# A change to a kernel

A Trainium2 kernel in Tile for eight cores. Each change is traced through the code before it is run; then its result is given, and at the end why.

## The inputs

From the reference program:

~~~python
D_MODEL = 1024
BATCH = 1
SEQ = 1024
DEPTH = 2
H_DN = 4
DK_DN = 128
DV_DN = 128
DN_CONV = 4
DN_CHUNK = 64
H_FOX = 4
D_FOX = 128
D_DIFF = 64
H_DIFF = D_MODEL // (2 * D_DIFF)
ROPE_THETA = 10000.0
Q_BLOCK = 128
D_FF = 128 * ((8 * D_MODEL // 3 + 127) // 128)
FFN_CONV = 3
EPS = 1e-6
N_EVEN = (DEPTH + 1) // 2
N_ODD = DEPTH // 2
DN_QKV = H_DN * (2 * DK_DN + DV_DN)
EV_SIZES = (DN_QKV, H_DN * DV_DN, H_DN, H_DN, H_FOX * D_FOX, H_FOX * D_FOX, H_FOX * D_FOX, H_FOX)
EV_IN = DN_QKV + H_DN * DV_DN + 2 * H_DN + 3 * H_FOX * D_FOX + H_FOX
OD_IN = 3 * D_MODEL
kernel_name = 'hybrid_deltanet_fox_diffattn_convffn'
_drawn_inputs = setup_float32
def setup_float32(seed: int = 0) -> dict:
    key = jax.random.key(0)
    ks = jax.random.split(key, 20)
    f32 = jnp.float32
    nrm = lambda kk, shape, scale: jax.random.normal(kk, shape, f32) * scale
    dt = jnp.exp(jax.random.uniform(ks[5], (N_EVEN, H_DN), f32, math.log(1e-3), math.log(1e-1)))
    return {
        'x': nrm(ks[0], (BATCH, SEQ, D_MODEL), 1.0),
        'ev_norm_w': 1.0 + nrm(ks[1], (N_EVEN, D_MODEL), 0.02),
        'ev_w_in': nrm(ks[2], (N_EVEN, D_MODEL, EV_IN), D_MODEL ** -0.5),
        'dn_conv_w': nrm(ks[3], (N_EVEN, DN_CONV, DN_QKV), DN_CONV ** -0.5),
        'dn_a_log': jnp.log(jax.random.uniform(ks[4], (N_EVEN, H_DN), f32, 1.0, 16.0)),
        'dn_dt_bias': dt + jnp.log(-jnp.expm1(-dt)),
        'dn_norm_w': 1.0 + nrm(ks[6], (N_EVEN, DV_DN), 0.02),
        'fox_f_bias': 2.0 + nrm(ks[7], (N_EVEN, H_FOX), 0.5),
        'ev_w_out': nrm(ks[8], (N_EVEN, D_MODEL, D_MODEL), D_MODEL ** -0.5),
        'od_norm_w': 1.0 + nrm(ks[9], (N_ODD, D_MODEL), 0.02),
        'od_w_in': nrm(ks[10], (N_ODD, D_MODEL, OD_IN), D_MODEL ** -0.5),
        'diff_lambda': nrm(ks[11], (N_ODD, 4, D_DIFF), 0.1),
        'diff_subln_w': 1.0 + nrm(ks[12], (N_ODD, 2 * D_DIFF), 0.02),
        'od_w_out': nrm(ks[13], (N_ODD, D_MODEL, D_MODEL), D_MODEL ** -0.5),
        'ffn_norm_w': 1.0 + nrm(ks[14], (DEPTH, D_MODEL), 0.02),
        'ffn_w_up': nrm(ks[15], (DEPTH, D_MODEL, 2 * D_FF), D_MODEL ** -0.5),
        'ffn_conv_w': nrm(ks[16], (DEPTH, FFN_CONV, D_FF), FFN_CONV ** -0.5),
        'ffn_conv_b': nrm(ks[17], (DEPTH, D_FF), 0.02),
        'ffn_w_down': nrm(ks[18], (DEPTH, D_FF, D_MODEL), D_FF ** -0.5),
        'final_norm_w': 1.0 + nrm(ks[19], (D_MODEL,), 0.02),
    }
def setup_float32(seed=0):
    import zlib
    import numpy as np
    out = dict(_drawn_inputs(seed))
    spreads = {}
    factors = {'dn_norm_w': 5.028,
     'od_norm_w': 3.233,
     'diff_subln_w': 6.279,
     'ffn_norm_w': 2.696,
     'ffn_conv_b': 4.001,
     'final_norm_w': 2.837}
    for name, (base, spread) in spreads.items():
        noise = np.random.default_rng([zlib.crc32(name.encode()), seed]).standard_normal(out[name].shape)
        drawn = base * np.exp(spread * noise) if base else spread * noise
        out[name] = __import__('jax').numpy.asarray(drawn.astype(out[name].dtype))
    for name, factor in factors.items():
        out[name] = (out[name] * factor).astype(out[name].dtype)
    return out
def setup_inputs():
    return {k: jnp.asarray(v).astype(jnp.bfloat16) for k, v in setup_float32(0).items()}
~~~

## The kernel

This version passes the check below. Parts that the changes do not touch are left out, as marked.

~~~python
import math
import numpy as np
from concourse import bass, mybir
BF = mybir.dt.bfloat16
F16 = mybir.dt.float16
F32 = mybir.dt.float32
ALU = mybir.AluOpType
AF = mybir.ActivationFunctionType
AX = mybir.AxisListType.X
RG = [list(range(8))]
D = 1024
FF = 2816
FC = FF // 8
EPS = 1e-6
NEG = -1.0e9
LAMBDA_INIT = 0.8 - 0.6 * math.exp(-0.3)
DBG = None
def input_shard_spec():
    return {"x": (None, ("core_a", "core_b", "hbm"), None)}
def _bf16(a):
    import ml_dtypes
    return np.ascontiguousarray(a).astype(ml_dtypes.bfloat16)
def _constants():
# ... lines 24 to 43 left out
    cs = np.concatenate([np.tile(np.cos(ang), (4, 1)), np.tile(np.sin(ang), (4, 1))], axis=1)
# ... lines 45 to 50 left out
class _Gate:
    def __init__(self, tc):
        self.tc = tc
    def __call__(self, dma, behind, order_only=False):
        self.tc.add_manual_dep(
            dma.ins,
            behind.ins.name,
            mybir.DependencyInfo(
                mybir.DependencyClass.NoSync if order_only else mybir.DependencyClass.Sync, mybir.DependencyReason.DATA
            ),
            reason="load window",
        )
        return dma
def kernel(tc, ins, outs):
    nc = tc.nc
    out = outs[0]
    V, S, G, T, SY = nc.vector, nc.scalar, nc.gpsimd, nc.tensor, nc.sync
# ... lines 68 to 75 left out
    gate = _Gate(tc)
    from contextlib import ExitStack
    with ExitStack() as st:
        P = st.enter_context(tc.sbuf_pool(name="persist", bufs=1))
        W = st.enter_context(tc.sbuf_pool(name="work", bufs=2))
# ... lines 81 to 83 left out
        PSA = stA.enter_context(tc.psum_pool(name="psuma", bufs=1))
        def psa(name="a", dt=F32, shape=(128, 512)):
            return PSA.tile(list(shape), dt, name=name, tag="a", bufs=4)
        def dump(ap):
            n = ap.free_size()
            dt_ = P.tile([128, n], BF, name="dbgt")
            V.tensor_copy(out=dt_[:], in_=ap)
            SY.dma_start(out=out[0].rearrange("(p a) d -> p (a d)", p=128)[:, 0:n], in_=dt_[:])
        epsd = P.tile([128, 1], F32, name="epsd")
        V.memset(epsd[:], EPS)
        warm_t = P.tile([128, 1], F32, name="warm_t")
        def act_table(func, after):
            n = after.shape[0]
            S.activation(out=warm_t[0:n, :], in_=after, func=func, scale=0.0, bias=epsd[0:n, :])
        def bcast(cc, k, sendt, recvt, **kw):
            cc.remote_dma_broadcast_einops(recvt, sendt, remote_sem=cc.sems[k], **kw)
            cc.wait_inc(cc.sems[k], 16, acquire=[recvt])
        expo = P.tile([128, 2, 8], F32, name="expo")
        V.memset(expo[:, 0, :], -0.5)
        V.memset(expo[:, 1, :], 0.5)
        def power(dst, src, a):
            return G.tensor_tensor(out=dst, in0=src, in1=expo[:, a, 0 : src.free_size()], op=ALU.pow)
        def inv_sqrt(dst, src):
            V.tensor_scalar(out=dst, in0=src, scalar1=EPS, scalar2=None, op0=ALU.add)
            return power(dst, dst, 0)
        def rstd_of(parts, n):
            ss = W.tile([128, 4], F32, name="ss", tag="ss")
            junk = W.tile([128, 512], F16, name="junk", tag="junk", bufs=1)
            for a, ap in enumerate(parts):
                m = ap.free_size()
                S.activation(
                    out=junk[:, 0:m], in_=ap, func=AF.Square, scale=n**-0.5, accum_out=ss[:, a : a + 1]
                )
            if len(parts) == 2:
                V.tensor_tensor(out=ss[:, 0:1], in0=ss[:, 0:1], in1=ss[:, 1:2], op=ALU.add)
            inv_sqrt(ss[:, 3:4], ss[:, 0:1])
            return ss[:, 3:4]
        def norm_t(xap, widx, name, ps):
            r = rstd_of([xap[:, 0:512], xap[:, 512:1024]], D)
            hn = W.tile([128, D], F16, name="hnrow", tag="hnrow", bufs=1)
            hT = W.tile([128, 8, 128], F16, name="hT" + name, tag="hT", bufs=1)
            V.tensor_scalar(out=hn[:, 0:512], in0=xap[:, 0:512], scalar1=r, scalar2=None, op0=ALU.mult)
            S.activation(out=hn[:, 512:1024], in_=xap[:, 512:1024], func=AF.Copy, scale=r)
            for g in range(2):
                p = ps("tp", F16, (128, 4, 128))
                for k in range(4):
                    T.transpose(p[:, k, :], hn[:, 512 * g + 128 * k : 512 * g + 128 * k + 128], ident)
                scale_t(hT, p, widx, 4 * g, 4)
            return hT, hn
        def scale_t(hT, p, widx, k0, n):
            V.tensor_tensor(
                out=hT[:, k0 : k0 + n, :],
                in0=p[:, 0:n, :],
                in1=nw[:, widx, k0 : k0 + n].unsqueeze(2).to_broadcast([128, n, 128]),
                op=ALU.mult,
            )
        def out_proj(steps, wt, pc, widx=None, ps=None, pieces=None):
# ... lines 141 to 150 left out
            rr = W.tile([128, 8, 132], F16, name="rr", tag="rr", bufs=1)
            x16 = W.tile([128, D], F16, name="x16", tag="hnrow", bufs=1)
            hT = W.tile([128, 8, 128], F16, name="hT", tag="hT", bufs=1)
            ss = W.tile([128, 4], F32, name="ss", tag="ss")
            junk = W.tile([128, 512], F16, name="junk", tag="junk", bufs=1)
# ... lines 156 to 178 left out
            def send_rstd(ps, func, behind):
                rs = W.tile([128, 132], F16, name="rs", tag="rs", bufs=1)
# ... lines 181 to 192 left out
        def half_mm(c, grp, wt, pc, count, done):
            for l_, r_ in grp:
                T.matmul(pc[c], lhsT=l_, rhs=wt(r_, c), start=(done[c] == 0), stop=(done[c] == count[c] - 1))
                done[c] += 1
        def gather_hn(cc, hT, ts):
            for g in range(4):
                bcast(cc, g, hT[:, 2 * g : 2 * g + 2, :], ts[g], repeat="R p k f -> S p R k f")
        def hn_tiles(pieces):
            hn = [W.tile([128, 8, 2, 128], F16, name=f"hn{g}", tag=f"hn{g}", bufs=1)[:] for g in range(2)]
            if len(pieces) == 3:
                return hn + [W.tile([128, 8, 4, 128], F16, name="hn2", tag="hn2", bufs=1)[:]]
            tail = W.tile([128, 2, 8, 2, 128], F16, name="hn2", tag="hn2", bufs=1)
            return hn + [tail[:, 0], tail[:, 1]]
        def at_k(hn, k):
            for t in hn:
                if k < t.shape[2]:
                    return t[:, :, k, :]
                k -= t.shape[2]
        def proj(outs_, hn, wfn, ks=range(8)):
            last = None
            for k in ks:
                for c, ap in outs_:
                    last = T.matmul(
                        ap, lhsT=wfn(k), rhs=at_k(hn, k)[:, 4 * c : 4 * c + 4, :], start=(k == 0), stop=(k == 7)
                    )
            return last
        def warm(p, n, src):
            for _ in range(n):
                T.matmul(p, lhsT=ident, rhs=src, start=True, stop=True)
        xb = L0.tile([128, 3 + D], BF, name="xb", tag="pad", bufs=2)[:, 0:D]
        SY.dma_start(out=xb, in_=ins["x"][0])
        c16 = P.tile([128, 1280], F16, name="c16")
# ... lines 225 to 227 left out
        nw = P.tile([128, 4, 8], BF, name="nw")
        SY.dma_start(out=nw[:, 0, :], in_=ins["ev_norm_w"][0].rearrange("(k p) -> p k", p=128))
        evw = ins["ev_w_in"][0].rearrange("(k p) c -> p k c", p=128)
        w12 = L0.tile([128, 8, 12], BF, name="w12")
        SY.dma_start(out=w12[:, :, 0:8], in_=evw[:, :, 2048:2056])
        SY.dma_start(out=w12[:, :, 8:12], in_=evw[:, :, 3592:3596])
        brow = L0.tile([128, 12], BF, name="brow")
# ... lines 235 to 237 left out
        wqkv = L0.tile([128, 8, 3, 128], BF, name="wqkv")
        def load_qkv(a):
            return SY.dma_start(
                out=wqkv[:, :, a, :], in_=evw[:, :, bass.ds(head * 128 + half * 2056 + 512 * a, 128)]
            )
        cbf = P.tile([128, 512], BF, name="cbf")
        idbf, neg_incl, neg_qk, onesbf = (cbf[:, 128 * a : 128 * a + 128] for a in range(4))
        SY.dma_start(out=cbf[:], in_=cbf_d[:, :])
        c32 = P.tile([128, 384], F32, name="c32")
# ... lines 247 to 249 left out
        cwt = L0.tile([128, 3, 4], BF, name="cwt")
# ... lines 251 to 254 left out
        alog = L0.tile([128, 4], BF, name="alog")
        SY.dma_start(out=alog[:], in_=ins["dn_a_log"][0].partition_broadcast(128))
        x32 = P.tile([128, D], F32, name="x32")
        hT0, hrow = norm_t(xb, 0, "0", psa)
        hn = hn_tiles((2, 2, 2, 2))
        gall = L0.tile([128, 8, 12], F32, name="gall")
        with tc.collective(replica_groups=RG, shared_outs=[*hn, gall[:]], sems=5) as cc:
# ... lines 262 to 266 left out
            gt = L0.tile([128, 3, 12], F32, name="gt")
            V.tensor_tensor(out=gt[:, 0, :], in0=pg[:], in1=brow[:], op=ALU.add)
            V.tensor_scalar(out=gt[:, 0, 0:4], in0=gt[:, 0, 0:4], scalar1=-1.0, scalar2=None, op0=ALU.mult)
            V.tensor_scalar(out=gt[:, 0, 8:12], in0=gt[:, 0, 8:12], scalar1=-1.0, scalar2=None, op0=ALU.mult)
# ... lines 271 to 273 left out
        V.tensor_copy(out=x32[:], in_=xb)
        def ld(**kw):
            return gate(SY.dma_start(**kw), gs_i)
        gate(load_qkv(0), gs_i)
        ld(out=c16[:, 128:1280], in_=c16_d[:, 128:1280])
        gate(load_qkv(2), gs_i)
        wz = L0.tile([128, 8, 512], BF, name="wz")
        ld(out=wz[:], in_=evw[:, :, 1536:2048])
        dnw = L0.tile([128, 128], BF, name="dnw")
        ld(out=dnw[:], in_=ins["dn_norm_w"][0].partition_broadcast(128))
        for a, nm_ in ((1, "ffn_norm_w"), (2, "od_norm_w"), (3, "ffn_norm_w")):
            ld(out=nw[:, a, :], in_=ins[nm_][a // 3 if a != 2 else 0].rearrange("(k p) -> p k", p=128))
        def load_wout(src, behind):
            t = P.tile([128, 8, D], BF, name="wout", tag="wout")
            s = src.rearrange("(k p) n -> p k n", p=128)
            for g in range(2):
                gate(SY.dma_start(out=t[:, 4 * g : 4 * g + 4, :], in_=s[:, 4 * g : 4 * g + 4, :]), behind)
            return t
        def load_wup(i, behind):
            t = P.tile([128, 8, 2, FC], BF, name="wup", tag="wup")
            src = ins["ffn_w_up"][i].rearrange("(k p) c -> p k c", p=128)
            for g in range(2):
                gate(SY.dma_start(out=t[:, :, g, :], in_=src[:, :, bass.ds(pid * FC + g * FF, FC)]), behind)
            return t
        def load_ffn_small(i, behind):
            cw = W.tile([128, 3, 4], BF, name="fcw", tag="fcw")
            src = ins["ffn_conv_w"][i].rearrange("t c -> c t")
            cb = ins["ffn_conv_b"][i].unsqueeze(1)
            for t in range(3):
                n = 128 if t < 2 else 96
                gate(SY.dma_start(out=cw[0:n, t, 0:3], in_=src[bass.ds(pid * FC + t * 128, n), :]), behind)
                gate(SY.dma_start(out=cw[0:n, t, 3:4], in_=cb[bass.ds(pid * FC + t * 128, n), :]), behind)
            return cw
        def load_wdown(i, behind):
            t = P.tile([128, 8, 3, D], BF, name="wdown", tag="wdown")
            src = ins["ffn_w_down"][i].rearrange("(r q) n -> q r n", r=8)
            for a in range(3):
                n = 128 if a < 2 else 96
                for g in range(2):
                    gate(
                        SY.dma_start(
                            out=t[0:n, 4 * g : 4 * g + 4, a, :], in_=src[128 * a : 128 * a + n, 4 * g : 4 * g + 4]
                        ),
                        behind,
                    )
            return t
# ... lines 320 to 324 left out
        osend = L0.tile([128, 8, 128], F16, name="osend")
        orx = L0.tile([128, 8, 128], F16, name="orx")
        kcol = gt[:, 1, 0:1]
        def gate_col(A, a):
            t = A.tile([128, 8], F32, name=f"gate{a}")
            V.tensor_copy(out=t[:], in_=gall[:, :, bass.ds(head + 4 * a, 1)].squeeze(2))
            return t
        def proj_v(dst, hn, wfn, ps, rr=None):
            for g in range(2):
                p = ps("pv", F32, (128, 4, 128))
                for b in range(4):
                    for k in range(8):
                        T.matmul(
                            p[:, b, :], lhsT=at_k(hn, k)[:, 4 * g + b, :], rhs=wfn(k), start=(k == 0), stop=(k == 7)
                        )
                if rr is None:
                    S.activation(out=dst[:, 4 * g : 4 * g + 4, :], in_=p[:], func=AF.Copy)
                else:
                    for b in range(4):
                        S.activation(
                            out=dst[:, 4 * g + b, :], in_=p[:, b, :], func=AF.Copy, scale=rr[:, 4 * g + b : 4 * g + b + 1]
                        )
        zs = L0.tile([128, 4, 128], F16, name="zs")
        def z_gate(A, ps, behind=None):
            pz = ps("pz")
            for k in range(8):
                T.matmul(pz[:], lhsT=hT0[:, k, :], rhs=wz[:, k, :], start=(k == 0), stop=(k == 7))
            zt = A.tile([128, 512], F32, name="zt")
            S.activation(out=zt[:], in_=pz[:], func=AF.Tanh, scale=0.5)
            first = V.scalar_tensor_tensor(
                out=zs[:].rearrange("p a b -> p (a b)"), in0=zt[:], scalar=1.0, in1=pz[:], op0=ALU.add, op1=ALU.mult
            )
            if behind is not None:
                gate(first, behind, order_only=True)
            V.scalar_tensor_tensor(
                out=zs[:], in0=zs[:], scalar=0.5, in1=dnw[:].unsqueeze(1).to_broadcast([128, 4, 128]), op0=ALU.mult, op1=ALU.mult
            )
        def deltanet():
            with ExitStack() as sa:
                A = sa.enter_context(tc.sbuf_pool(name="dn", bufs=1))
                PS0 = sa.enter_context(tc.psum_pool(name="psumd", bufs=1))
                def psc(name="c", dt=F32, shape=(128, 512)):
                    return PS0.tile(list(shape), dt, name=name, tag="c", bufs=2)
                def pse(name="e", dt=F32, shape=(128, 512)):
                    return PS0.tile(list(shape), dt, name=name, tag="e", bufs=3)
                def psf(name="f", dt=F32, shape=(128, 512)):
                    return PS0.tile(list(shape), dt, name=name, tag="f", bufs=3)
                gbeta = gate_col(A, 0)
                gdt = gate_col(A, 1)
                pk_ = [psf(f"pdn{c}") for c in range(2)]
                proj([(0, pk_[0][:]), (1, pk_[1][:])], hn, lambda k: wqkv[:, k, 1, :])
                cwf = A.tile([128, 3, 4], F32, name="cwf")
                V.tensor_copy(out=cwf[:], in_=cwt[:])
                dg = A.tile([128, 3, 4, 128], BF, name="dg", tag="dg")
                def diag(a, behind=None):
                    for t in range(4):
                        d_ = V.tensor_scalar(
                            out=dg[:, a, t, :], in0=idbf, scalar1=cwf[:, a, t : t + 1], scalar2=0.5, op0=ALU.mult, op1=ALU.mult
                        )
                        if behind is not None:
                            gate(d_, behind, order_only=True)
                def silu_half(dst, p):
                    th = A.tile([128, 512], F32, name="th", tag="th", bufs=2)
                    S.activation(out=th[:], in_=p, func=AF.Tanh)
                    return V.scalar_tensor_tensor(out=dst, in0=th[:], scalar=1.0, in1=p, op0=ALU.add, op1=ALU.mult)
                conv_mm = {}
                def conv_silu(a, p, norm, hook=None):
                    pad = A.tile([128, 3 + D], F16, name=f"pad{a}", tag="pad", bufs=2)
                    V.memset(pad[:, 0:3], 0.0)
                    sil = A.tile([128, D], F16, name=f"sil{a}")
                    for c in range(2):
                        sl = slice(512 * c, 512 * c + 512)
                        S.activation(out=pad[:, 3 + 512 * c : 515 + 512 * c], in_=p[c][:], func=AF.Copy)
                        pc = psf("pconv")
                        for t in range(4):
                            conv_mm[a, c] = T.matmul(
# ... lines 401 to 406 left out
                        if hook:
                            hook(c)
                        silu_half(sil[:, sl], pc[:])
                        if norm is not None:
                            sq = A.tile([128, 512], BF, name="sq", tag="sq", bufs=2)
                            V.tensor_tensor(out=sq[:], in0=sil[:, sl], in1=sil[:, sl], op=ALU.mult)
                            pn = pse("pn", F32, (128, 4))
                            for b in range(4):
                                T.matmul(
# ... lines 416 to 421 left out
                            V.tensor_scalar(
                                out=norm[:, 0, 4 * c : 4 * c + 4], in0=pn[:], scalar1=EPS, scalar2=None, op0=ALU.add
                            )
                            if a == 1:
                                cs4 = slice(4 * c, 4 * c + 4)
                                V.reciprocal(out=ecol[:, 4, cs4], in_=norm[:, 0, cs4])
                                V.tensor_tensor(out=ecol[:, 4, cs4], in0=ecol[:, 4, cs4], in1=ecol[:, 3, cs4], op=ALU.mult)
                    return sil
                Zps = {}
                def fill_zp(l):
                    Zps[l] = A.tile([128, 8, 128], F16, name=f"Zp{l}", tag="Zp", bufs=4)
                    G.tensor_copy(out=Zps[l][:], in_=ident.unsqueeze(1).to_broadcast([128, 8, 128]))
                for l in range(1, 5):
                    fill_zp(l)
                act_table(AF.Tanh, kcol)
                diag(1)
                ea = A.tile([128, 4], F32, name="ea")
                S.activation(out=ea[:], in_=alog[:], func=AF.Exp)
                ecol = A.tile([128, 6, 8], F32, name="ecol")
                S.activation(out=ecol[:, 3, :], in_=gbeta[:], func=AF.Exp)
                nk = A.tile([128, 3, 8], F32, name="nk")
                nq = A.tile([128, 1, 8], F32, name="nq")
                col = A.tile([128, 4, 8], F32, name="col")
                hl = A.tile([128, 2, 8], F16, name="hl")
                hl_i = []
                E = [A.tile([128, 4, 128], F16, name=f"E{g}") for g in range(2)]
# ... lines 448 to 484 left out
                def front(c):
                    if c == 0:
                        gate_sums()
                    else:
                        for g in range(2):
                            decay(E[g], g, neg_incl)
                kT = conv_silu(1, pk_, nk, front)
                AT = A.tile([128, 8, 128], F16, name="AT")
                Kbg = A.tile([128, 8, 256], F16, name="Kbg")
                KDQ = A.tile([128, 8, 256], F16, name="KDQ")
                for g in range(2):
# ... lines 496 to 500 left out
                    if g == 1:
                        kk = A.tile([128, 4, 128], F16, name="kk")
# ... lines 503 to 512 left out
                X = A.tile([128, 8, 128], F16, name="X")
                XT = A.tile([128, 8, 128], F16, name="XT")
                zp_i = {}
                def level(l):
                    s = 1 << l
                    ATls = A.tile([128, 8, 128], F16, name="ATl", tag="ATl", bufs=4)
# ... lines 519 to 525 left out
                    for g in range(2):
# ... lines 527 to 534 left out
                        def ev(t, odd):
                            return t[:, bs, :].rearrange("p b (n two s) -> p (b n) two s", two=2, s=s)[:, :, odd, :]
                        def ev1(t, b, odd):
                            return t[:, 4 * g + b, :].rearrange("p (n two s) -> p n two s", two=2, s=s)[:, :, odd, :]
# ... lines 539 to 556 left out
                        for b in range(4):
                            T.matmul(
                                px[:, 1, 64 * b : 64 * b + 64],
                                lhsT=Zp[:, 4 * g + b, :],
                                rhs=ev1(XT, b, 1),
                                start=True,
                                stop=True,
                            )
                        if l < 6:
                            S.activation(out=ev(X, 0), in_=px[:, 0, :].rearrange("p (bn s) -> p bn s", s=s), func=AF.Copy)
                        S.activation(out=ev(XT, 1), in_=px[:, 1, :].rearrange("p (bn s) -> p bn s", s=s), func=AF.Copy)
                for l in range(7):
                    level(l)
                    if l in (1, 2):
                        fill_zp(l + 4)
                for a, src in ((0, col[:, 0, :]), (1, col[:, 2, :]), (2, col[:, 1, :])):
                    S.activation(out=ecol[:, a, :], in_=src, func=AF.Exp)
                QgT = A.tile([128, 8, 128], F16, name="QgT")
                def k_part(g):
                    bs = slice(4 * g, 4 * g + 4)
                    p = pse("tpk", F16, (128, 4, 128))
                    for b in range(4):
                        T.transpose(p[:, b, :], kT[:, 512 * g + 128 * b : 512 * g + 128 * b + 128], ident)
                    for dst, a in ((Kbg, 0), (KDQ, 1)):
                        V.tensor_tensor(
                            out=dst[:, bs, 0:128], in0=p[:], in1=ecol[:, a, bs].unsqueeze(2).to_broadcast([128, 4, 128]), op=ALU.mult
                        )
                def v_part(g):
                    bs = slice(4 * g, 4 * g + 4)
                    p = pse("tpv", F16, (128, 4, 128))
                    for b in range(4):
                        T.transpose(p[:, b, :], vT[:, 512 * g + 128 * b : 512 * g + 128 * b + 128], ident)
                    V.tensor_tensor(
                        out=Kbg[:, bs, 128:256], in0=p[:], in1=nk[:, 2, bs].unsqueeze(2).to_broadcast([128, 4, 128]), op=ALU.mult
                    )
                def qk_part(g):
                    bs = slice(4 * g, 4 * g + 4)
                    V.tensor_tensor(
                        out=QgT[:, bs, :],
                        in0=qT[:, 512 * g : 512 * g + 512].rearrange("p (b c) -> p b c", b=4),
                        in1=eqs[g][:],
                        op=ALU.mult,
                    )
                    pq = pse("pqk", F32, (128, 4, 128))
                    for b in range(4):
                        sl = slice(512 * g + 128 * b, 512 * g + 128 * b + 128)
                        T.matmul(pq[:, b, :], lhsT=kT[:, sl], rhs=qT[:, sl], start=True, stop=True)
                    V.tensor_tensor(out=KDQ[:, bs, 128:256], in0=pq[:], in1=Er[g][:], op=ALU.mult)
                for a in (1, 2):
                    power(nk[:, a, :], nk[:, 0, :], a - 1)
                for dst, a in ((1, 1), (5, 3)):
                    e_ = V.tensor_tensor(out=ecol[:, dst, :], in0=ecol[:, a, :], in1=nk[:, 1, :], op=ALU.mult)
                    gate(e_, zp_i[1], order_only=True)
                for g in range(2):
                    k_part(g)
                eqs = [A.tile([128, 4, 128], F16, name=f"eq{g}") for g in range(2)]
                Er = [A.tile([128, 4, 128], F16, name=f"Er{g}") for g in range(2)]
                for g in range(2):
                    decay(eqs[g][:], g)
                    G.tensor_tensor(
                        out=Er[g][:], in0=E[g][:], in1=nk[:, 1, 4 * g : 4 * g + 4].unsqueeze(2).to_broadcast([128, 4, 128]), op=ALU.mult
                    )
                diag(0, hl_i[0])
                diag(2, hl_i[0])
                for a in (0, 2):
                    p = [psf(f"pdn{c}") for c in range(2)]
                    for c in range(2):
                        proj([(c, p[c][:])], hn, lambda k: wqkv[:, k, a, :])
                    if a == 0:
                        qT = conv_silu(0, p, nq)
                        for g in range(2):
                            qk_part(g)
                    else:
                        vT = conv_silu(2, p, None)
                        for g in range(2):
                            v_part(g)
                WU = A.tile([128, 8, 256], F16, name="WU")
                MT = A.tile([128, 8, 128], F16, name="MT")
                PT = A.tile([128, 8, 128], F16, name="PT")
                for g in range(4):
                    p = psc("pwu", F32, (128, 2, 256))
                    for b in range(2):
                        T.matmul(p[:, b, 0:256], lhsT=XT[:, 2 * g + b, :], rhs=Kbg[:, 2 * g + b, :], start=True, stop=True)
                    bs = slice(2 * g, 2 * g + 2)
                    if g % 2:
                        V.tensor_tensor(
                            out=WU[:, bs, :], in0=p[:], in1=ecol[:, 5, bs].unsqueeze(2).to_broadcast([128, 2, 256]), op=ALU.mult
                        )
                    else:
                        for b in range(2):
                            S.activation(
                                out=WU[:, 2 * g + b, :], in_=p[:, b, :], func=AF.Copy, scale=ecol[:, 5, 2 * g + b : 2 * g + b + 1]
                            )
                    p2 = pse("pmp", F32, (128, 2, 256))
                    for b in range(2):
                        T.matmul(p2[:, b, :], lhsT=WU[:, 2 * g + b, 0:128], rhs=KDQ[:, 2 * g + b, :], start=True, stop=True)
                    S.activation(out=MT[:, bs, :], in_=p2[:, :, 0:128], func=AF.Copy, scale=-1.0)
                    V.tensor_tensor(out=PT[:, bs, :], in0=QgT[:, bs, :], in1=p2[:, :, 128:256], op=ALU.subtract)
                S16 = A.tile([128, 8, 128], F16, name="S16")
                S32 = A.tile([128, 2, 128], F32, name="S32")
                sq = A.tile([128, 128], F16, name="osq", tag="osq", bufs=2)
                so = A.tile([128, 3, 8], F32, name="so")
                po = [pse("po", F32, (128, 4, 128)) for _ in range(2)]
                for b in range(8):
                    o_ = po[b // 4][:, b % 4, :]
                    if b < 7:
                        p = psc("pst", F32, (128, 128))
                        T.matmul(p[:], lhsT=KDQ[:, b, 0:128], rhs=WU[:, b, 128:256], start=True, stop=(b == 0))
                        if b > 0:
                            T.matmul(p[:], lhsT=MT[:, b, :], rhs=S16[:, b, :], start=False, stop=True)
                            V.scalar_tensor_tensor(
                                out=S16[:, b + 1, :], in0=S32[:, b % 2, :], scalar=ecol[:, 2, b : b + 1], in1=p[:], op0=ALU.mult, op1=ALU.add
                            )
                            upd = V.scalar_tensor_tensor(
                                out=S32[:, (b + 1) % 2, :], in0=S32[:, b % 2, :], scalar=ecol[:, 2, b : b + 1], in1=p[:], op0=ALU.mult, op1=ALU.add
                            )
                        else:
                            V.tensor_copy(out=S16[:, 1, :], in_=p[:])
                            S.activation(out=S32[:, 1, :], in_=p[:], func=AF.Copy)
                    if b > 0:
                        T.matmul(o_, lhsT=PT[:, b, :], rhs=S16[:, b, :], start=True, stop=False)
                    T.matmul(o_, lhsT=KDQ[:, b, 128:256], rhs=WU[:, b, 128:256], start=(b == 0), stop=True)
                    S.activation(out=sq[:], in_=o_, func=AF.Square, scale=128.0**-0.5, accum_out=so[:, 0, b : b + 1])
                    if b in (4, 6, 7):
                        bs = {4: slice(0, 4), 6: slice(4, 6), 7: slice(6, 8)}[b]
                        gate(
                            V.scalar_tensor_tensor(
                                out=so[:, 1, bs], in0=nq[:, 0, bs], scalar=128.0 * EPS, in1=so[:, 0, bs], op0=ALU.mult, op1=ALU.add
                            ),
                            upd,
                            order_only=True,
                        )
                        power(so[:, 2, bs], so[:, 1, bs], 0)
                z_gate(A, psf, upd)
                for b0, n in ((0, 4), (4, 2), (6, 2)):
                    bs = slice(b0, b0 + n)
                    gate(
                        V.tensor_tensor(
                            out=osend[:, bs, :],
                            in0=po[b0 // 4][:, b0 % 4 : b0 % 4 + n, :],
                            in1=so[:, 2, bs].unsqueeze(2).to_broadcast([128, n, 128]),
                            op=ALU.mult,
                        ),
                        upd,
                        order_only=True,
                    )
        def fox():
            with ExitStack() as sa:
                A = sa.enter_context(tc.sbuf_pool(name="fox", bufs=1))
                PS0 = sa.enter_context(tc.psum_pool(name="psumx", bufs=1))
                def psf(name="f", dt=F32, shape=(128, 512)):
                    return PS0.tile(list(shape), dt, name=name, tag="f", bufs=4)
                def pst0(name="t", dt=F32, shape=(128, 512)):
                    return PS0.tile(list(shape), dt, name=name, tag="t", bufs=2)
                def pso(name="o", dt=F32, shape=(128, 128)):
                    return PS0.tile(list(shape), dt, name=name, tag="o", bufs=2)
                glf = gate_col(A, 2)
                act_table(AF.Exp, kcol)
                kfT = A.tile([128, D], F16, name="kfT")
                qfT = A.tile([128, D], F16, name="qfT")
                for a, dst, sc in ((1, kfT, 1.0), (0, qfT, 128.0 ** -0.5)):
                    pp = [psf("pqk") for _ in range(2)]
                    proj([(c, pp[c][:]) for c in range(2)], hn, lambda k: wqkv[:, k, a, :])
                    for c in range(2):
                        S.activation(out=dst[:, 512 * c : 512 * c + 512], in_=pp[c][:], func=AF.Copy, scale=sc)
                ex = A.tile([128, 8], F32, name="ex")
                V.memset(ex[:, 0:1], 0.0)
                for b in range(7):
                    V.tensor_tensor(out=ex[:, b + 1 : b + 2], in0=ex[:, b : b + 1], in1=glf[:, b : b + 1], op=ALU.add)
                pcs = psf("pcf", F32, (128, 8))
                T.matmul(pcs[:], lhsT=ucum, rhs=glf[:], start=True, stop=False)
                T.matmul(pcs[:], lhsT=ones32, rhs=ex[:], start=False, stop=True)
                ccol = A.tile([128, 8], F32, name="ccol")
                V.tensor_copy(out=ccol[:], in_=pcs[:])
                crow = A.tile([128, 8, 128], F32, name="crow")
                for g in range(2):
                    p = psf("prow", F32, (128, 4, 128))
                    for b in range(4):
                        T.matmul(
                            p[:, b, :],
                            lhsT=ccol[:, 4 * g + b : 4 * g + b + 1].to_broadcast([128, 128]),
                            rhs=id32,
                            start=True,
                            stop=True,
                        )
                    S.activation(out=crow[:, 4 * g : 4 * g + 4, :], in_=p[:], func=AF.Copy)
                vf = A.tile([128, 8, 128], F16, name="vf")
                proj_v(vf, hn, lambda k: wqkv[:, k, 2, :], psf)
                crowf = crow[:].rearrange("p a b -> p (a b)")
                mx = A.tile([128, 8, 2], F32, name="mx")
                nm = A.tile([128, 8], F32, name="nm")
                den = A.tile([128, 2, 8], F32, name="den")
                for i in range(7, -1, -1):
                    N = 128 * (i + 1)
                    qs = qfT[:, 128 * i : 128 * i + 128]
                    nch = (N + 511) // 512
                    scr = A.tile([128, D], F32, name="scr", tag="scr", bufs=2)
                    for ch in range(nch):
                        n0, n1 = 512 * ch, min(512 * ch + 512, N)
                        n = n1 - n0
                        p = psf("pmx")
                        T.matmul(p[:, 0:n], lhsT=qs, rhs=kfT[:, n0:n1], start=True, stop=(n1 != N))
                        if n1 == N:
                            T.matmul(p[:, n - 128 : n], lhsT=idbf, rhs=neg_qk, start=False, stop=True)
                        V.tensor_tensor_reduce(
                            out=scr[:, n0:n1],
                            in0=p[:, 0:n],
                            in1=crowf[:, n0:n1],
                            scale=1.0,
                            scalar=-3.0e38,
                            op0=ALU.subtract,
                            op1=ALU.max,
                            accum_out=mx[:, i, ch : ch + 1],
# ... lines 770 to 773 left out
                    PF = A.tile([128, D], F16, name="PF", tag="PF", bufs=2)
# ... lines 775 to 782 left out
                    PFT = A.tile([128, 8, 128], F16, name="PFT", tag="PFT", bufs=2)
                    S.activation(out=PFT[:, 0 : i + 1, :], in_=pt[:, 0 : i + 1, :], func=AF.Copy)
                    p = pso("pof")
                    for j in range(i + 1):
                        T.matmul(p[:], lhsT=vf[:, j, :], rhs=PFT[:, j, :], start=(j == 0), stop=(j == i))
                    S.activation(out=osend[:, i, :], in_=p[:], func=AF.Copy)
                    if i == 4:
                        z_gate(A, psf)
        with tc.If(half == 0) as cmp:
            deltanet()
        with cmp.Else():
            fox()
        with tc.collective(replica_groups=RG, shared_outs=[orx[:]], sems=1) as cc:
            bcast(cc, 0, osend[:], orx[:], rearrange="R p S f -> S p R f")
        if DBG == "osend":
            dump(osend[:].rearrange("p a b -> p (a b)")); return
        PS1 = st.enter_context(tc.psum_pool(name="psum1", bufs=1))
        def pss(name="s", dt=F32, shape=(128, 512)):
            return PS1.tile(list(shape), dt, name=name, tag="s", bufs=5)
        def pst(name="t", dt=F32, shape=(128, 512)):
            return PS1.tile(list(shape), dt, name=name, tag="t", bufs=3)
        oh = orx[:].rearrange("p (h e) f -> p h e f", e=2)
        warm(pss("warm")[:], 6, osend[:, 4:8, :])
        og = L0.tile([128, 4, 128], F16, name="og")
        V.tensor_tensor(out=og[:], in0=zs[:], in1=oh[:, :, 0, :], op=ALU.mult)
        ogT = L0.tile([128, 4, 128], F16, name="ogT")
        p = pst("pog", F16, (128, 4, 128))
        for h in range(4):
            T.transpose(p[:, h, :], og[:, h, :], ident)
        V.tensor_copy(out=ogT[:], in_=p[:])
        def wo0(r, c):
            return wout0[:, r, 512 * c : 512 * c + 512]
        gof = [(oh[:, h, 1, :], 4 + h) for h in range(4)]
        gdn = [(ogT[:, h, :], h) for h in range(4)]
        hnrr = out_proj(
            [(0, gof), (1, gof), (0, gdn), (1, gdn)], wo0, [pst("pout")[:], pst("pout")[:]], widx=1, ps=pss, pieces=(2, 2, 4)
        )
        if DBG == "x1":
            dump(x32[:]); return
        def ffn(i, wup, cw, wdown, hnrr, on_gather=None, widx=None):
            fst = ExitStack()
            FP = fst.enter_context(tc.sbuf_pool(name=f"ffn{i}", bufs=2))
            cf = FP.tile([128, 3, 4], F32, name="fcf", tag="fcf")
# ... lines 826 to 830 left out
            hr = [FP.tile([128, 8, 128], F16, name=f"hr{t}", tag=f"hr{t}", bufs=1) for t in range(3)]
            gact = []
            pgs = [[pss("pgate") for _ in range(2)] for _ in range(2)] + [[pss("pgate"), pst("pgate")]]
            def gate_mm(t, ks):
                return proj(
                    [(c, pgs[t][c][0 : tm[t], :]) for c in range(2)],
                    hn,
                    lambda k: wup[:, k, 0, 128 * t : 128 * t + tm[t]],
                    ks=ks,
                )
            for g in range(2):
                for t in range(3):
                    behind = gate_mm(t, range(2 * g, 2 * g + 2))
            if on_gather:
                on_gather(behind)
            send_rstd(pst, AF.Silu, behind)
            for t in range(3):
                gate_mm(t, range(4, 8))
            with tc.collective(replica_groups=RG, shared_outs=[h[:] for h in hr], sems=3) as cc:
                for t in range(3):
                    m = tm[t]
                    gp = FP.tile([128, 2 + D], F16, name="gp", tag="gp")
                    V.memset(gp[:, 0:2], 0.0)
                    a2 = FP.tile([128, D], F16, name="a2", tag="a2")
# ... lines 855 to 861 left out
                    S.activation(
                        out=a2[0:m, :], in_=gp[0:m, 2 : 2 + D], func=AF.Identity, scale=cf[0:m, t, 2:3], bias=cf[0:m, t, 3:4]
                    )
                    t1 = FP.tile([128, D], F16, name="t1", tag="t1")
                    t0 = FP.tile([128, D], F16, name="t0", tag="t0")
                    S.activation(out=t1[0:m, :], in_=gp[0:m, 1 : 1 + D], func=AF.Copy, scale=cf[0:m, t, 1:2])
                    V.tensor_scalar(out=t0[0:m, :], in0=gp[0:m, 0:D], scalar1=cf[0:m, t, 0:1], scalar2=None, op0=ALU.mult)
                    V.tensor_tensor(out=t1[0:m, :], in0=t1[0:m, :], in1=a2[0:m, :], op=ALU.add)
                    V.tensor_tensor(out=t1[0:m, :], in0=t1[0:m, :], in1=t0[0:m, :], op=ALU.add)
                    ga = FP.tile([128, D], F16, name=f"ga{t}", tag=f"ga{t}", bufs=1)
                    S.activation(out=ga[0:m, :], in_=t1[0:m, :], func=AF.Silu)
# ... lines 873 to 876 left out
                for t in range(3):
                    m = tm[t]
                    hm = FP.tile([128, 8, 128], F16, name="hm", tag="hm")
                    if t == 2:
                        V.memset(hm[96:128, :, :], 0.0)
                    for c in range(2):
                        p = pst("pval") if t == 0 else pss("pval")
                        proj(
                            [(c, p[0:m, :])],
# ... lines 886 to 907 left out
        MID = st.enter_context(tc.sbuf_pool(name="mid", bufs=1))
        wat = MID.tile([128, 8, 3, 128], BF, name="wat")
        odw = ins["od_w_in"][0].rearrange("(k p) c -> p k c", p=128)
        cs = MID.tile([128, 2048], F16, name="cs")
        lamv = MID.tile([128, 4, 64], BF, name="lamv")
        subw = MID.tile([128, 2], BF, name="subw")
        finw = MID.tile([128, D], BF, name="finw")
        wout1 = None
        def load_mid(behind):
            nonlocal wout1
            for a in (1, 0, 2):
                gate(SY.dma_start(out=wat[:, :, a, :], in_=odw[:, :, bass.ds(pid * 128 + D * a, 128)]), behind)
            gate(SY.dma_start(out=cs[:], in_=cs_d[:, :]), behind)
            gate(SY.dma_start(out=lamv[:], in_=ins["diff_lambda"][0].partition_broadcast(128)), behind)
            gate(SY.dma_start(out=subw[:, 0:1], in_=ins["diff_subln_w"][0].unsqueeze(1)), behind)
            gate(SY.dma_start(out=finw[:], in_=ins["final_norm_w"][:].partition_broadcast(128)), behind)
            wout1 = load_wout(ins["od_w_out"][0], behind)
# ... lines 925 to 930 left out
        fins = [L1.tile([128, D], F16, name=f"rope{a}") for a in range(2)]
# ... lines 932 to 940 left out
        csr = L1.tile([128, 2, 8, 128], F16, name="csr")
# ... lines 942 to 946 left out
        for a in (1, 0):
            fin = fins[a]
            raw = L1.tile([128, D], F16, name="raw", tag="raw", bufs=2)
            tt = L1.tile([128, D], F16, name="ropet", tag="ropet", bufs=2)
# ... lines 951 to 964 left out
        prd = L1.tile([128, 2, 64], F32, name="prd")
        lv = lamv[:].rearrange("p (a two) d -> p a two d", two=2)
        gate(V.tensor_tensor(out=prd[:], in0=lv[:, :, 0, :], in1=lv[:, :, 1, :], op=ALU.mult), roped)
        lam = L1.tile([128, 4], F32, name="lam")
        V.tensor_reduce(out=lam[:, 0:2], in_=prd[:], axis=AX, op=ALU.add)
        S.activation(out=lam[:, 0:2], in_=lam[:, 0:2], func=AF.Exp)
        V.tensor_tensor(out=lam[:, 2:3], in0=lam[:, 1:2], in1=lam[:, 0:1], op=ALU.subtract)
        V.tensor_scalar(out=lam[:, 2:3], in0=lam[:, 2:3], scalar1=-LAMBDA_INIT, scalar2=None, op0=ALU.add)
        subf = L1.tile([128, 1], F32, name="subf")
        gate(V.tensor_scalar(out=subf[:], in0=subw[:, 0:1], scalar1=1.0 - LAMBDA_INIT, scalar2=None, op0=ALU.mult), roped)
        kT2, qT2 = qk2
        v2 = L1.tile([128, 8, 128], F16, name="v2")
        rcol = L1.tile([128, 8], F32, name="rcol")
        V.tensor_copy(out=rcol[:], in_=rr[:, :, 128])
# ... lines 979 to 981 left out
        orc = L1.tile([128, 8, 128], F16, name="orc")
        oall = L1.tile([128, 8, 128], F32, name="oall")
        mx2 = L1.tile([128, 8, 2, 2], F32, name="mx2")
        rat = L1.tile([128, 8], F32, name="rat")
        nm2 = L1.tile([128, 8, 2], F32, name="nm2")
        dn2 = L1.tile([128, 8, 2, 2], F32, name="dn2")
        V.memset(dn2[:], 0.0)
        ds2 = L1.tile([128, 8, 2], F32, name="ds2")
        rd2 = L1.tile([128, 8, 2], F32, name="rd2")
        sso = L1.tile([128, 3, 8], F32, name="sso")
        for i in range(7, -1, -1):
            qs = slice(128 * i, 128 * i + 128)
            N = 128 * (i + 1)
            nch = (N + 511) // 512
            E = L1.tile([128, 2, D], F16, name="E", tag="E", bufs=2)
# ... lines 997 to 1046 left out
            PdT = L1.tile([128, 8, 128], F16, name="PdT", tag="PdT", bufs=2)
# ... lines 1048 to 1054 left out
            osq = L1.tile([128, 128], F16, name="osq", tag="osq", bufs=2)
            S.activation(out=osq[:], in_=po2[:], func=AF.Square, scale=rd2[:, i, 0:1], accum_out=sso[:, 0, i : i + 1])
            V.tensor_scalar(out=oall[:, i, :], in0=po2[:], scalar1=rd2[:, i, 0:1], scalar2=None, op0=ALU.mult)
        V.tensor_scalar(out=sso[:, 1, :], in0=sso[:, 0, :], scalar1=1.0 / 128, scalar2=None, op0=ALU.mult)
        inv_sqrt(sso[:, 2, :], sso[:, 1, :])
        on = L1.tile([128, 8, 128], F16, name="on")
        onT = L1.tile([128, 8, 128], F16, name="onT")
# ... lines 1062 to 1092 left out
        yo = W.tile([128, D], BF, name="yo", tag="hnrow", bufs=1)
        fo = out[0].rearrange("(r p) d -> p r d", p=128)
        ygs = [W.tile([128, 8, 256], BF, name=f"yg{g}", tag=f"hn{g}", bufs=1)[:] for g in range(2)]
        tail = W.tile([128, 2, 8, 256], BF, name="yg2", tag="hn2", bufs=1)
# ... lines 1097 to 1107 left out
~~~

## The check

Each version is built for the chip and then run in the instruction-level simulator with its race detector on. The run must end, and the outputs must be finite and agree with the reference within bounds. A version can fail by a data race, a semaphore race, a deadlock, NaN or inf, wrong values, a read of memory that it has not written, or a refusal by the build. The simulator fills memory that was never written with NaN and refuses most reads of bytes that still belong to an earlier tile. Tile gives a tile its slot at its first write; tiles of one tag take their slots in the order in which the code first writes them, while other ready work may be reordered; a deadlock over slots is found when the kernel is built.

## Change 1, to the kernel above

~~~diff
--- before.py
+++ after.py
@@ -345,10 +345,14 @@
                             out=dst[:, 4 * g + b, :], in_=p[:, b, :], func=AF.Copy, scale=rr[:, 4 * g + b : 4 * g + b + 1]
                         )
         zs = L0.tile([128, 4, 128], F16, name="zs")
-        def z_gate(A, ps, behind=None):
+        def z_gate(A, ps, behind=None, pe_behind=None):
+            dnh = A.tile([128, 128], F16, name="dnh")
+            G.tensor_scalar(out=dnh[:], in0=dnw[:], scalar1=0.5, scalar2=None, op0=ALU.mult)
             pz = ps("pz")
             for k in range(8):
-                T.matmul(pz[:], lhsT=hT0[:, k, :], rhs=wz[:, k, :], start=(k == 0), stop=(k == 7))
+                mm = T.matmul(pz[:], lhsT=hT0[:, k, :], rhs=wz[:, k, :], start=(k == 0), stop=(k == 7))
+                if pe_behind is not None:
+                    gate(mm, pe_behind, order_only=True)
             zt = A.tile([128, 512], F32, name="zt")
             S.activation(out=zt[:], in_=pz[:], func=AF.Tanh, scale=0.5)
             first = V.scalar_tensor_tensor(
@@ -356,9 +360,7 @@
             )
             if behind is not None:
                 gate(first, behind, order_only=True)
-            V.scalar_tensor_tensor(
-                out=zs[:], in0=zs[:], scalar=0.5, in1=dnw[:].unsqueeze(1).to_broadcast([128, 4, 128]), op0=ALU.mult, op1=ALU.mult
-            )
+            G.tensor_tensor(out=zs[:], in0=zs[:], in1=dnh[:].unsqueeze(1).to_broadcast([128, 4, 128]), op=ALU.mult)
         def deltanet():
             with ExitStack() as sa:
                 A = sa.enter_context(tc.sbuf_pool(name="dn", bufs=1))
@@ -633,43 +635,51 @@
                 WU = A.tile([128, 8, 256], F16, name="WU")
                 MT = A.tile([128, 8, 128], F16, name="MT")
                 PT = A.tile([128, 8, 128], F16, name="PT")
-                for g in range(4):
-                    p = psc("pwu", F32, (128, 2, 256))
-                    for b in range(2):
-                        T.matmul(p[:, b, 0:256], lhsT=XT[:, 2 * g + b, :], rhs=Kbg[:, 2 * g + b, :], start=True, stop=True)
-                    bs = slice(2 * g, 2 * g + 2)
-                    if g % 2:
-                        V.tensor_tensor(
-                            out=WU[:, bs, :], in0=p[:], in1=ecol[:, 5, bs].unsqueeze(2).to_broadcast([128, 2, 256]), op=ALU.mult
-                        )
-                    else:
+                for g in range(2):
+                    bs = slice(4 * g, 4 * g + 4)
+                    for part in range(2):
+                        sl = slice(128 * part, 128 * part + 128)
+                        p = psc("pwu", F32, (128, 4, 128))
+                        for b in range(4):
+                            T.matmul(p[:, b, :], lhsT=XT[:, 4 * g + b, :], rhs=Kbg[:, 4 * g + b, sl], start=True, stop=True)
+                        if part == 1:
+                            V.tensor_tensor(
+                                out=WU[:, bs, sl], in0=p[:], in1=ecol[:, 5, bs].unsqueeze(2).to_broadcast([128, 4, 128]), op=ALU.mult
+                            )
+                        else:
+                            for b in range(4):
+                                S.activation(
+                                    out=WU[:, 4 * g + b, sl], in_=p[:, b, :], func=AF.Copy, scale=ecol[:, 5, 4 * g + b : 4 * g + b + 1]
+                                )
+                    for h in range(2):
+                        bs = slice(4 * g + 2 * h, 4 * g + 2 * h + 2)
+                        p2 = pse("pmp", F32, (128, 2, 256))
                         for b in range(2):
-                            S.activation(
-                                out=WU[:, 2 * g + b, :], in_=p[:, b, :], func=AF.Copy, scale=ecol[:, 5, 2 * g + b : 2 * g + b + 1]
-                            )
-                    p2 = pse("pmp", F32, (128, 2, 256))
-                    for b in range(2):
-                        T.matmul(p2[:, b, :], lhsT=WU[:, 2 * g + b, 0:128], rhs=KDQ[:, 2 * g + b, :], start=True, stop=True)
-                    S.activation(out=MT[:, bs, :], in_=p2[:, :, 0:128], func=AF.Copy, scale=-1.0)
-                    V.tensor_tensor(out=PT[:, bs, :], in0=QgT[:, bs, :], in1=p2[:, :, 128:256], op=ALU.subtract)
+                            bb = 4 * g + 2 * h + b
+                            T.matmul(p2[:, b, :], lhsT=WU[:, bb, 0:128], rhs=KDQ[:, bb, :], start=True, stop=True)
+                        S.activation(out=MT[:, bs, :], in_=p2[:, :, 0:128], func=AF.Copy, scale=-1.0)
+                        V.tensor_tensor(out=PT[:, bs, :], in0=QgT[:, bs, :], in1=p2[:, :, 128:256], op=ALU.subtract)
                 S16 = A.tile([128, 8, 128], F16, name="S16")
                 S32 = A.tile([128, 2, 128], F32, name="S32")
                 sq = A.tile([128, 128], F16, name="osq", tag="osq", bufs=2)
                 so = A.tile([128, 3, 8], F32, name="so")
+                pst_mm = None
                 po = [pse("po", F32, (128, 4, 128)) for _ in range(2)]
                 for b in range(8):
                     o_ = po[b // 4][:, b % 4, :]
                     if b < 7:
                         p = psc("pst", F32, (128, 128))
-                        T.matmul(p[:], lhsT=KDQ[:, b, 0:128], rhs=WU[:, b, 128:256], start=True, stop=(b == 0))
+                        mm = T.matmul(p[:], lhsT=KDQ[:, b, 0:128], rhs=WU[:, b, 128:256], start=True, stop=(b == 0))
+                        pst_mm = mm if b == 1 else pst_mm
                         if b > 0:
                             T.matmul(p[:], lhsT=MT[:, b, :], rhs=S16[:, b, :], start=False, stop=True)
-                            V.scalar_tensor_tensor(
+                            upd = V.scalar_tensor_tensor(
                                 out=S16[:, b + 1, :], in0=S32[:, b % 2, :], scalar=ecol[:, 2, b : b + 1], in1=p[:], op0=ALU.mult, op1=ALU.add
                             )
-                            upd = V.scalar_tensor_tensor(
-                                out=S32[:, (b + 1) % 2, :], in0=S32[:, b % 2, :], scalar=ecol[:, 2, b : b + 1], in1=p[:], op0=ALU.mult, op1=ALU.add
-                            )
+                            if b < 6:
+                                V.scalar_tensor_tensor(
+                                    out=S32[:, (b + 1) % 2, :], in0=S32[:, b % 2, :], scalar=ecol[:, 2, b : b + 1], in1=p[:], op0=ALU.mult, op1=ALU.add
+                                )
                         else:
                             V.tensor_copy(out=S16[:, 1, :], in_=p[:])
                             S.activation(out=S32[:, 1, :], in_=p[:], func=AF.Copy)
@@ -687,7 +697,8 @@
                             order_only=True,
                         )
                         power(so[:, 2, bs], so[:, 1, bs], 0)
-                z_gate(A, psf, upd)
+                z_gate(A, psf, upd, pst_mm)
+                warm(psf("warm")[:], 8, S16[:, 0:4, :])
                 for b0, n in ((0, 4), (4, 2), (6, 2)):
                     bs = slice(b0, b0 + n)
                     gate(
@@ -802,7 +813,6 @@
         def pst(name="t", dt=F32, shape=(128, 512)):
             return PS1.tile(list(shape), dt, name=name, tag="t", bufs=3)
         oh = orx[:].rearrange("p (h e) f -> p h e f", e=2)
-        warm(pss("warm")[:], 6, osend[:, 4:8, :])
         og = L0.tile([128, 4, 128], F16, name="og")
         V.tensor_tensor(out=og[:], in0=zs[:], in1=oh[:, :, 0, :], op=ALU.mult)
         ogT = L0.tile([128, 4, 128], F16, name="ogT")
~~~

### Trace

1. Hunks in order.
   - `z_gate` gains `pe_behind`, a new tile `dnh` (F16, 256 bytes per partition) in pool `A`, a GpSimd `tensor_scalar`, and order-only edges on the eight `pz` matmuls.
   - Its closing vector instruction becomes a GpSimd `tensor_tensor` on `zs`.
   - The `WU` loop becomes two groups of four blocks split by column half. Tag "c" serves `pwu`, tag "e" serves `pmp`.
   - The state loop records `pst_mm` at b == 1, moves `upd` to the `S16` update, and skips the last `S32` update.
   - After `z_gate`, `warm(psf("warm")[:], 8, S16[:, 0:4, :])` is added: tag "f", reading `S16`.
   - The old `warm(pss("warm")[:], 6, osend[:, 4:8, :])` is removed: tag "s".

2. Are the new GpSimd operands legal? `G.tensor_scalar(out=dnh[:], in0=dnw[:], scalar1=0.5...)` reads bf16 `dnw` in SBUF and writes fp16 SBUF. The second, `G.tensor_tensor(out=zs[:], in0=zs[:], in1=dnh...)`, has both inputs and its output in SBUF at 4 x 128 elements. The Trainium skill page on PSUM forbids GpSimd any PSUM operand, and none is there: `pz` is read only by `S.activation` and by `first` on the vector engine. Arithmetic: `zs` = (tanh + 1) * pz, then times 0.5 * dnw, as before apart from one fp16 rounding of `dnh`.

3. Who writes `dnw` and `dnh` before those reads? `dnw` is loaded by `ld(out=dnw[:], ...)` in the outer code; `dnh` is written whole by the `G.tensor_scalar` further above its use. The product on Pool reads what the vector engine wrote in `zs`; Tile tracks that access across engines and places the semaphore. `fox` also calls `z_gate(A, psf)`, with `pe_behind` None, once at i == 4; `dnh` then lives in the "fox" pool.

4. Does the `WU` loop cover every block? For g = 0, part = 0: `p` is [128, 4, 128] fp32, 512 words, one 2 KiB bank. Four matmuls take `XT` 0 to 3 and `Kbg[..., 0:128]`; four activations write `WU[:, 0..3, 0:128]`, scaled by column 5. For part = 1 the vector instruction writes `WU[:, 0:4, 128:256]`. For g = 1 the blocks are 4 to 7, so all 8 x 256 columns are written. Each matmul has start=True and stop=True on disjoint columns and nothing accumulates across them, so a bit clear over the bank costs nothing.

5. Does `pmp` read written bytes? g = 0, h = 1: `bb` = 2 and 3, reading `WU[:, bb, 0:128]`, written in part 0, against `KDQ[:, bb, :]`. `p2` fills 2 x 256 fp32, one bank. `MT` and `PT` get `bs` = 2:4; at g = 1, h = 1 they get 6:8. Four trips cover 0 to 7.

6. Could tags "c", "e" and "f" deadlock? Their bank counts are 2 + 3 + 3 = 8, unchanged. Four `pwu` tiles rotate in two slots, each evacuated by instructions depending only on itself and `ecol`. `pmp` uses "e" before the two `po` tiles, and no later "e" tile is written. In "f", `pz` and then "warm" follow the `pdn`/`pconv` tiles, all consumed by `conv_silu`, though part of that function is left out. The order-only edge puts the `pz` matmuls behind the b == 1 state matmul, which was traced earlier and does not depend on `pz`. No cycle appears.

7. Is the skipped `S32` update needed? At b = 1 the update writes `S32[:, 0]` from `S32[:, 1]`. At b = 5 it writes `S32[:, 0]`, which b = 6 reads for `S16[:, 7, :]`. At b = 6 the old code wrote `S32[:, 1]`, which b = 7 never reads because of `if b < 7`. The omission is harmless. `upd` is set first at b = 1 and used first at b = 4.

8. Is every byte of `S16[:, 0:4, :]` written before the new `warm`? The tile is allocated by `S16 = A.tile([128, 8, 128], F16, name="S16")`, with its own name in a bufs=1 pool. Run the loop:
   - b = 0: `V.tensor_copy(out=S16[:, 1, :], in_=p[:])`.
   - b = 1: `S16[:, b + 1, :]` writes index 2.
   - b = 2: index 3. b = 6: index 7.
   - b = 7: no write.

   The written indices are 1 to 7. No line writes index 0. The recurrence never notices, since both matmul reads, `rhs=S16[:, b, :]`, sit under `if b > 0`. The slice 0:4 takes indices 0, 1, 2, 3.

9. Could an unseen line fill index 0? From the allocation of `S16` to the `warm` call, the code is printed whole; no memset or copy to index 0 stands there. The helper `warm` is also printed: `T.matmul(p, lhsT=ident, rhs=src, start=True, stop=True)` eight times, each streaming all 512 columns, so columns 0 to 127 come from bytes this tile never wrote. They are fresh NaN or an earlier tenant's leftovers. That the "warm" bank has no reader does not cancel the read itself.

10. Does this path run? `deltanet()` lies under `tc.If(half == 0)`, the branch for the DeltaNet cores, with no data condition inside it. The call is unconditional there, so the read occurs under any schedule.

11. Does removing the old `warm` take away a needed wait? It read `osend` and wrote a "s" bank that nothing read; `og` keeps its own dependencies on `zs` and `orx`, so no consumer relied on it.

12. Weighing: the hunks on `z_gate`, `WU` and `S32` hold. The one fault is the read of `S16[:, 0, :]`, certain on every schedule. NaN in the scratch bank would only be its consequence, as the operand read precedes the product. The forecast is that the run stops at a read of never-written memory at the new warm-up matmuls.

Verdict before the run: it reads memory that it has not written, or goes out of bounds (chance of passing: 4 in 100).

### Result

The version read memory that it had not written, or went out of bounds.

~~~text
concourse.bass_interp.WorkerFailure: Worker process crashed during simulation: 1 (exit code 1), 3 (exit code 1), 5 (exit code 1), 7 (exit code 1)
Worker 1 raised RuntimeError: Attempt to read data for sbuf tensor S16_880 (id: 93) accessed memory that's partially uninitialized
(The other workers' errors are in this exception's `raised`, and on stderr.)
~~~

## Trying a fix

Steps 8 to 10 found this fault. The message's `S16_880` is the tile `S16`, partially uninitialized because index 0 is never written, and the new warm-up reads `S16[:, 0:4, :]`. Workers 1, 3, 5 and 7 are likely the four cores in the `deltanet` arm.

~~~diff
--- before.py
+++ after.py
@@ -699,5 +699,5 @@
                         power(so[:, 2, bs], so[:, 1, bs], 0)
                 z_gate(A, psf, upd, pst_mm)
-                warm(psf("warm")[:], 8, S16[:, 0:4, :])
+                warm(psf("warm")[:], 8, S16[:, 1:5, :])
                 for b0, n in ((0, 4), (4, 2), (6, 2)):
                     bs = slice(b0, b0 + n)
~~~

Indices 1 to 4 are written at b = 0 to 3, so all 4 x 128 columns that the warm-up reads hold data, and Tile orders the reads after those writes. The product still fills one bank of 512 fp32 words, and no tile or slot is added. What remains is a second fault hidden by the first, in the moved GpSimd work or the order-only edges; the trace found none. Chance of passing: 90 in 100.

The patched version passed the check.

The pass confirms that `S16[:, 1:5, :]` holds written data; the patched version was not run on a chip. The patch cures the fault and drops no hunk. Of the writes to `S16`, the warm-up now needs those up to b = 3, where the slice 0:4 needed those up to b = 2. No other printed place needs mending. Matching the worker numbers to the `deltanet` arm was a guess at the left-out line that sets `half`. No hunk was tested alone.

## Why change 1 failed

The deciding rule comes from the check: a plain matmul's read of memory that was never written fails, even where nothing uses the product. Before the change, `if b > 0` kept the state loop's matmuls off the unwritten block, and the old warm-up read `osend`, which either arm fills.

On a chip the matmul would stream whatever bytes lie there into a scratch bank that no line reads. Its `start=True` overwrites, and `z_gate`'s `pz` results sit in another tile, so the printed code shows no effect on the output: only the checker objects (not run on a chip).

The trace in hindsight. Steps 8 to 10 decided it and hold. Step 6 leaned on `conv_silu`, partly left out, for the release of tag "f"; the build produced a program that ran, and the patched version keeps those tags, which settles the doubt about slots. Steps 2 to 7 and 11, which cleared the other hunks, are in line with the pass of the patched version, where only the slice was changed, though no hunk was run alone. Step 2 counted an fp16 rounding of `dnh` that does not occur for these inputs: half of a bf16 weight near 5 is exact in fp16. Nothing in the verdict turned on it.

To carry over. When a new read, even that of a dummy or warm-up matmul, is pointed at an existing tile, list the indices that the code really writes before it and compare them with the new slice; a recurrence that starts at index 1 may leave index 0 unwritten.
